# A change to a kernel

A Trainium2 kernel in raw Bass. Each change is traced through the code before it is run; then its result is given, and at the end why.

## The inputs

From the reference program:

~~~python
D_MODEL = 1024
BATCH = 1
SEQ = 512
DEPTH = 2
N_GROUPS = 4
GROUP_WIDTH = D_MODEL // N_GROUPS
D_MIX = N_GROUPS * GROUP_WIDTH
HEAD_DIM = 64
N_HEADS_G = GROUP_WIDTH // HEAD_DIM
RWKV_LORA = 32
RWKV_DECAY_SCALE = math.exp(-0.5)
RWKV_LNX_EPS = 64e-5
RWKV_IN = 3 * GROUP_WIDTH + 2 * RWKV_LORA
RWKV_COLS = RWKV_IN + GROUP_WIDTH
BRANCH_COLS = 4 * GROUP_WIDTH
W_IN_COLS = RWKV_COLS + 3 * BRANCH_COLS
CONV_WIDTH = 3
MOBA_BLOCK = 256
MOBA_TOPK = 3
MOBA_QBLOCK = 128
RET_CHUNK = 128
REL_BUCKETS = 32
REL_MAX_DIST = 128
NORM_EPS = 1e-6
kernel_name = "hymba_style_rwkv7_conv_moba_retnet_hybrid"
_drawn_inputs = setup_inputs
def setup_inputs(seed: int = 0) -> dict:
    key = jax.random.key(seed)
    ks = jax.random.split(key, 17)
    f32 = jnp.float32
    nrm = lambda k, shape: jax.random.normal(k, shape, f32)
    G, L = GROUP_WIDTH, RWKV_LORA
    return {
        "x": nrm(ks[0], (BATCH, SEQ, D_MODEL)),
        "norm_w": 1.0 + 0.02 * nrm(ks[1], (DEPTH, D_MODEL)),
        "w_in": nrm(ks[2], (DEPTH, D_MODEL, W_IN_COLS)) * D_MODEL ** -0.5,
        "w_out": nrm(ks[3], (DEPTH, D_MIX, D_MODEL)) * D_MIX ** -0.5,
        "rwkv_mu": jax.random.uniform(ks[4], (DEPTH, RWKV_IN), f32),
        "rwkv_w0": 0.5 * nrm(ks[5], (DEPTH, G)),
        "rwkv_w2": nrm(ks[6], (DEPTH, L, G)) * 0.5 * L ** -0.5,
        "rwkv_a0": 0.5 * nrm(ks[7], (DEPTH, G)),
        "rwkv_a2": nrm(ks[8], (DEPTH, L, G)) * 0.5 * L ** -0.5,
        "rwkv_k_k": 0.85 + 0.05 * nrm(ks[9], (DEPTH, G)),
        "rwkv_k_a": 1.0 + 0.05 * nrm(ks[10], (DEPTH, G)),
        "rwkv_r_k": 0.1 * nrm(ks[11], (DEPTH, N_HEADS_G, HEAD_DIM)),
        "rwkv_lnx_w": 1.0 + 0.02 * nrm(ks[12], (DEPTH, G)),
        "rwkv_lnx_b": 0.02 * nrm(ks[13], (DEPTH, G)),
        "conv_w": nrm(ks[14], (DEPTH, CONV_WIDTH, G)) * CONV_WIDTH ** -0.5,
        "rel_bias": 0.5 * nrm(ks[15], (REL_BUCKETS, N_HEADS_G)),
        "final_norm_w": 1.0 + 0.02 * nrm(ks[16], (D_MODEL,)),
    }
def setup_inputs(seed=0):
    import zlib
    import numpy as np
    out = dict(_drawn_inputs(seed))
    spreads = {}
    factors = {'rwkv_k_k': 8.0,
     'rwkv_lnx_w': 6.953,
     'rwkv_lnx_b': 6.882,
     'final_norm_w': 8.165,
     'rel_bias': 3.522}
    for name, (base, spread) in spreads.items():
        noise = np.random.default_rng([zlib.crc32(name.encode()), seed]).standard_normal(out[name].shape)
        drawn = base * np.exp(spread * noise) if base else spread * noise
        out[name] = __import__('jax').numpy.asarray(drawn.astype(out[name].dtype))
    for name, factor in factors.items():
        out[name] = (out[name] * factor).astype(out[name].dtype)
    return out
~~~

## The kernel

This version passes the check below. Parts that the changes do not touch are left out, as marked.

~~~python
import math
from contextlib import ExitStack
import numpy as np
import concourse.bass as bass
from concourse import mybir
F32 = mybir.dt.float32
F32R = mybir.dt.float32r
I32 = mybir.dt.int32
U8 = mybir.dt.uint8
ALU = mybir.AluOpType
ACT = mybir.ActivationFunctionType
AX_X = mybir.AxisListType.X
P = 128
DEPTH = 2
T = 512
D = 1024
G = 256
HEADS = 4
N = 64
NT = T // P
KT = D // P
CH = 64
NCH = T // CH
MATS = NT * HEADS
# ... lines 25 to 27 left out
NORM_EPS = 1e-6
LNX_EPS = 64e-5
MASKED = -1e30
BLK = 16
RAW, HI, LO = 2, 4, 4
DIST = T + P
PITCH = CH * CH + CH
# ... lines 35 to 41 left out
TILES = ["k0", "k1", "wa", "r0", "r1", "v0", "v1", "rwkv_g0", "rwkv_g1",
# ... lines 43 to 55 left out
    return sum(high_on_pool(j) == on_pool for j in range(i))
MU, W0, A0, KKP, KAP, RKP, LNW, LNB, CONVW = 0, 7, 9, 11, 13, 15, 17, 19, 21
N_ROWS = 27
# ... lines 59 to 65 stand in the diff
for _n, _w in CONSTS:
    COL[_n] = (_at, _at + _w)
# ... lines 68 to 77 left out
    out, at = [], 0
# ... lines 79 to 84 left out
def layer_steps():
    s = [("k_pair",)]
    s += [("shift", "k0"), ("shift", "k1"), ("kk_input",), ("shift", "wa"), ("shift", "r0"), ("kk_square",),
          ("kk_norm",), ("kk_unit", 0), ("lora_tanh",), ("shift", "r1"), ("kk_unit", 1), ("lora",), ("shift", "v0"), ("decay_scan",), ("shift", "v1"),
          ("decay_exp",), ("factors", 0), ("gate", "rwkv", 0), ("factors", 1), ("gate", "rwkv", 1), ("factors", 2)]
    s += [("copy", "rq0"), ("copy", "rq1"), ("bonus",), ("rotate", "rq0"),
# ... lines 91 to 109 stand in the diff
        if c % 2:
            mid[12 + c].insert(0, ("chain", c))
    after[9] += [("ret_root",), ("ret_recip", 0)]
    for u in range(UNITS + 1):
        if u > 0:
            mid[11 + 2 * u].append(("attend_turn", u - 1))
            after[11 + 2 * u].append(("attend_values", u - 1))
            if u % 3 == 0:
                after[11 + 2 * u].append(("attend_out", u // 3 - 1))
        if u in (1, 2, 3):
            after[11 + 2 * u].append(("chain", 2 * u))
# ... lines 121 to 128 stand in the diff
                    (26, ("ln_scale", 0)), (27, ("ln_scale", 1)), (28, ("rwkv_finish", 0))]:
        after[i].append(step)
    for i in range(slots):
        step, job = last[i // 2], project_name(last[i // 2])
        s += [("quarter", job, 2 * (i % 2))] + mid[i] + [("quarter", job, 2 * (i % 2) + 1)]
        if i < slots - 1:
            s += [step] * (i % 2) + after[i]
# ... lines 136 to 142 stand in the diff
        return f"{step[1]}_g{step[2]}"
    if kind in ("conv_c", "conv_h", "conv_b"):
        return {"conv_c": "cc", "conv_h": "ch", "conv_b": "cb"}[kind] + str(step[1])
# ... lines 146 to 149 left out
def bank_jobs():
    turns = [(f"h{t}{a}", 4 + (2 * t + a) % 4, 1) for t in range(NT) for a in range(2)]
    pro = [("nw0", 2, 0), ("nw1", 3, 0)] + turns + [("params0", 4, 1), ("params1", 5, 1)]
    layer = []
    projections = []
    def proj(name, readers, bank=None):
# ... lines 156 to 163 left out
    for step in STEPS:
        kind = step[0]
# ... lines 166 to 188 left out
        elif kind == "wide":
            if step[1] == 0:
                proj(f"wide{step[2]}", 2, step[2])
        elif kind == "inverse_x":
            layer += [(f"x{BLK}_0", 5, 1), (f"x{BLK}_1", 6, 1)]
# ... lines 194 to 202 stand in the diff
            layer += [(f"s{step[1]}_{hh}", 2 + hh, 1) for hh in range(2)]
        elif kind == "attend_turn":
            layer += [(f"pt{step[1]}_{hh}", 2 + hh, 1) for hh in range(2)]
# ... lines 206 to 216 left out
        elif kind == "chunk_y1":
            layer += [("y0", 5, 1), ("y1", 6, 2)]
# ... lines 219 to 229 stand in the diff
            layer += [("ret_ms0", 2, 1), ("ret_ms1", 3, 1)]
        elif kind == "out":
            if step[1] % 4 == 0:
# ... lines 233 to 236 left out
def trunk_kernel(nc, x, norm_w, w_in, w_out, rwkv_mu, rwkv_w0, rwkv_w2, rwkv_a0, rwkv_a2, rwkv_k_k,
# ... lines 238 to 246 left out
        for name, bank, readers in names:
# ... lines 248 to 253 left out
        bank, nf, nr, readers = place[part, name]
# ... lines 255 to 258 left out
    with ExitStack() as ctx:
        def sb(name, shape, dt=F32):
            return ctx.enter_context(nc.sbuf_tensor(name, shape, dt))
        bank = [ctx.enter_context(nc.psum_tensor(f"bank{i}", [P, 512], F32)) for i in range(8)]
        XY = sb("x_or_y", [P, KT, T])
# ... lines 264 to 279 left out
        stat_hi = sb("stat_hi", [P, 2, T], F32R)
# ... lines 281 to 283 left out
        def page(i, n=1):
            return pages[:, i * PG:(i + n - 1) * PG + 1024]
        def pair(i):
            return page(i).rearrange("p (a t) -> p a t", a=2)
        def half(i, j):
            return pages[:, i * PG + 512 * j:i * PG + 512 * (j + 1)]
        def const(name):
            a, b = COL[name]
            return cst[:, a:b]
        ident, head_mean = const("ident"), const("head_mean")
        one, norm_eps, lnx_eps = (units[:, i:i + 1] for i in range(3))
        R, K, V, TH, TA, KN, PI = (pair(i) for i in (0, 1, 2, 3, 4, 5, 7))
        Pd = pages[:, 6 * PG:7 * PG].rearrange("p (a c t) -> p a c t", a=2, c=NCH)
        AR = pages[:, 8 * PG:8 * PG + 2048].rearrange("p (x a t) -> p x a t", x=2, a=2)
# ... lines 298 to 302 left out
        rows = {n: page(i).rearrange("p (t c) -> p t c", t=NT)
# ... lines 304 to 309 left out
        RQ, RK = pair(21), pair(22)
# ... lines 311 to 320 left out
        eps_page = page(10)
        norm_next = page(2)
        row_sum, row_scale, row_max = small[:, 0:4], small[:, 4:8], small[:, 20:24]
        mean_sq, root, rms = small[:, 8:12], small[:, 12:16], small[:, 16:20]
# ... lines 325 to 337 stand in the diff
            if name not in sem:
                sem[name] = ctx.enter_context(nc.semaphore(name))
            return sem[name]
        bank_full = [s(f"bank{i}_full") for i in range(8)]
        bank_read = [s(f"bank{i}_read") for i in range(8)]
        SIGNALS = {
# ... lines 344 to 350 stand in the diff
            "ret_high": 2, "ret_split": 2, "ln_high": 2, "ln_split": 2, "eye_set": 1, "half_used": 2, "half_split": 2,
        }
        def at(name, layer, n=None):
            return s(name), layer * SIGNALS[name] + (SIGNALS[name] if n is None else n)
        def full(job, layer):
            b, nf, _, _ = locate(job, layer)
            return bank_full[b], nf + 1
        def read(job, layer, n=None):
            b, _, nr, readers = locate(job, layer)
            return bank_read[b], nr + (readers if n is None else n)
        def ps(job, layer):
            return bank[locate(job, layer)[0]]
        def done(job, layer):
            return bank_read[locate(job, layer)[0]]
        def head_rows(hh):
            return slice(64 * hh, 64 * hh + 64)
# ... lines 367 to 392 left out
        block = ctx.enter_context(nc.Block())
        @block.sync
        def _(sp):
# ... lines 396 to 400 left out
            def load_weights(i):
# ... lines 402 to 408 left out
                else:
                    a, pair = divmod(j - len(TILES), 4)
# ... lines 411 to 553 left out
        def _(pe):
            mm = pe.matmul
            def begin(job, layer):
                b, nf, nr, _ = locate(job, layer)
                if nr > 0:
                    pe.wait_ge(bank_read[b], nr)
                return bank[b]
            def end(ins, job, layer):
                ins.then_inc(bank_full[locate(job, layer)[0]], 1)
# ... lines 563 to 584 left out
            for layer in range(DEPTH):
# ... lines 586 to 827 left out
                def chunk_b():
                    pe.wait_ge(*at("v_centred", layer))
                    banks = [begin(f"b{odd}", layer) for odd in range(2)]
# ... lines 831 to 836 left out
                def chunk_uw():
# ... lines 838 to 858 left out
                def chunk_q():
# ... lines 860 to 862 left out
                def by_chunk(what):
                    U, W = UW[:, :, 0, :], UW[:, :, 1, :]
                    banks = [begin(f"{what}{c}", layer) for c in range(2)]
# ... lines 866 to 886 left out
                def chain(c):
# ... lines 888 to 891 left out
                    else:
                        pe.wait_ge(*read(f"chain{c - 1}", layer))
# ... lines 894 to 899 left out
                def chunk_y():
                    pe.wait_ge(*read(f"chain{NCH - 2}", layer))
                    for c in range(2):
                        pe.wait_ge(*read(f"q{c}", layer))
                    for p in range(2):
                        for t in range(NT):
                            for hh in range(2):
                                for c in range(2):
                                    n, r, o = 2 * t + c, head_rows(hh), head_rows(hh ^ c)
                                    if n > 0:
                                        ins = mm(ps(f"y{c}", layer)[o, (p * NT + t) * CH:(p * NT + t + 1) * CH], ST[r, p, n, :],
# ... lines 911 to 956 stand in the diff
                        split_mean(f"var{p}", p)
                def ret_stat():
# ... lines 959 to 961 left out
                def out_rows(q, ts):
                    i = layer * len(STREAM) + len(TILES) + q
                    a, pair = divmod(q, 4)
                    hi, lo = (w[:, i % n].rearrange("p k c -> p (k c)") for w, n in ((w_hi, HI), (w_lo, LO)))
                    pe.wait_ge(s("w_split"), i + 1)
                    for j in range(2):
                        k = Y_ORDER[2 * pair + j]
                        wc = slice(j * T, (j + 1) * T)
                        if a == 0:
                            pe.wait_ge(*at("y_split", layer, 2 * pair + j + 1))
# ... lines 972 to 997 left out
                    out_rows(7, [3])
                run = dict(k_pair=k_pair, quarter=quarter, wide=wide, shift=shift, copy=copy, gate=gate, conv_c=conv_c, conv_h=conv_h,
# ... lines 1000 to 1006 stand in the diff
                        run[name](*args)
        @block.scalar
        def _(act):
# ... lines 1010 to 1017 left out
            for two in (0, 2):
                for t in (two, two + 1):
                    act.wait_ge(s(f"x_loaded{t}"), 16)
                    go(page(12), page(17 + t), ACT.Square, scale=D ** -0.5, accum_out=mean_sq[:, t:t + 1]).then_inc(s("x_mean"), 1)
# ... lines 1022 to 1025 left out
                if two == 0:
                    act.wait_ge(*raw_in(1, 0))
                    go(w_hi[:, 1, 0:KT // 2, :], raw_of(1, slice(0, KT // 2), P), ACT.Copy).then_inc(s("w_high_first"), 1)
# ... lines 1029 to 1042 left out
            for layer in range(DEPTH):
# ... lines 1044 to 1082 left out
                def decay_exp():
# ... lines 1084 to 1147 left out
                def inverse_eye():
# ... lines 1149 to 1156 left out
                def inverse_y():
# ... lines 1158 to 1160 left out
                def inverse_yt():
# ... lines 1162 to 1166 left out
                def corner_t():
# ... lines 1168 to 1193 left out
                def conv_c(p):
# ... lines 1195 to 1197 left out
                    go(CU[:, p, 2:T + 2], ps(f"cc{p}", layer)[:, :], ACT.Copy).then_inc(done(f"cc{p}", layer), 1)
                    weight_high(f"cc{p}", layer)
                def chunk_b():
# ... lines 1201 to 1205 left out
                def chunk_uw():
# ... lines 1207 to 1211 left out
                def chunk_y():
                    act.wait_ge(*at("y_ret", layer))
                    for c in range(2):
                        act.wait_ge(*full(f"y{c}", layer))
                        rows_to, rows_from = (slice(0, P), slice(0, P)) if c == 0 else (head_rows(0), head_rows(1))
                        go(y_chunks[rows_to, :, c, :], ps(f"y{c}", layer)[rows_from, :].rearrange("p (n i) -> p n i", i=CH), ACT.Copy)\
                            .then_inc(done(f"y{c}", layer), 1)
# ... lines 1219 to 1234 stand in the diff
                        .then_inc(s("ln_affine"), 1)
                def ln_square():
                    for p in range(2):
                        for c in range(2):
                            act.wait_ge(*read(f"y{c}", layer))
                        act.wait_ge(*full(f"ret_ms{p}", layer))
                        go(stat_hi[:, p, :], Y1[:, p, :], ACT.Square).then_inc(s("ln_high"), 1)
                        go(LNS[:, p, :], Y1[:, p, :], ACT.Square).then_inc(s("ln_sq"), 1)
# ... lines 1243 to 1246 left out
                def ret_root():
                    for p in range(2):
                        act.wait_ge(*read(f"ret_ms{p}", layer))
                        go(RSQ[:, p, :], RSQ[:, p, :], ACT.Sqrt).then_inc(s("ret_root"), 1)
# ... lines 1251 to 1292 left out
                run = dict(wide=wide, wide_out=wide_out, shift=shift, kk_input=kk_input, kk_norm=kk_norm, lora_tanh=lora_tanh, lora=lora, factors=factors,
                           decay_exp=decay_exp, gate=gate, copy=copy, to_rows=to_rows,
                           inverse_eye=inverse_eye, inverse_y=inverse_y, inverse_yt=inverse_yt, corner_t=corner_t, attend_scores=attend_scores, attend_turn=attend_turn, conv_c=conv_c, conv_h=conv_h, conv_b=conv_b, chunk_b=chunk_b,
                           chunk_uw=chunk_uw, chunk_y=chunk_y, retain_state=retain_state, retain_out=retain_out,
# ... lines 1297 to 1301 left out
        def _(dve):
            tt, ts, stt = dve.tensor_tensor, dve.tensor_scalar, dve.scalar_tensor_tensor
# ... lines 1304 to 1346 left out
            dve.tensor_copy(mean_r[:, :], head_mean).then_inc(s("mean_r"), 1)
            for layer in range(DEPTH):
                def pads():
                    dve.memset(Pd[:, :, :, 0:1], 1.0).then_inc(s("pads"), 1)
                def shift(job):
# ... lines 1352 to 1356 left out
                    if job == "wa":
                        tt(WSUM, b[0:n, :], WLOW, ALU.add).then_inc(done(job, layer), 1)
# ... lines 1359 to 1365 left out
                        .then_inc(done(job, layer), 1)
                    if layer == 0 and job in ("k0", "k1"):
# ... lines 1368 to 1375 stand in the diff
                    if layer == 0:
                        bias_runs(2)
                def kk_unit(p):
                    dve.wait_ge(*read(f"kk{p}", layer))
                    link(ts(KN[:, p, :], KN[:, p, :], 1e-12, None, ALU.max))
                    link(dve.reciprocal(KN[:, p, :], KN[:, p, :]))
                    stt(KN[:, p, :], K[:, p, :], par[:, layer, KKP + p:KKP + p + 1], KN[:, p, :], ALU.mult, ALU.mult).then_inc(s("kk_unit"), 1)
                def decay_scan():
# ... lines 1384 to 1386 left out
                    for p in range(2):
                        dve.tensor_tensor_scan(TH[:, p, :], const("chunk_reset"), TH[:, p, :], 0.0, ALU.mult, ALU.add).then_inc(s("decay_sum"), 1)
                def factors(part):
                    flat = Pd.rearrange("p a c t -> p (a c) t")
                    chunks = lambda v: v.rearrange("p a (c t) -> p (a c) t", t=CH)
                    def placed(to, a, b, name):
                        to, a, b = (v.rearrange("p (b o x) t -> p b o x t", o=2, x=2) for v in (chunks(to), a, b))
                        tt(to[:, :, 0], a[:, :, 0], b[:, :, 0], ALU.mult).then_inc(s(name), 1)
                        for x in range(2):
                            tt(to[:, :, 1, 1 - x], a[:, :, 1, x], b[:, :, 1, x], ALU.mult).then_inc(s(name), 1)
# ... lines 1397 to 1422 left out
                def bonus():
# ... lines 1424 to 1431 left out
                def scores(t):
                    for hh in range(2):
                        job = f"scores{t}{hh}"
                        dve.wait_ge(*full(job, layer))
                        tt(SC[:, slot(t, hh):slot(t, hh) + 3:2, :], ps(job, layer)[:, :].rearrange("p (a c) -> p a c", a=2),
                           const("score_mask").unsqueeze(1).to_broadcast([P, 2, 256]), ALU.mult).then_inc(done(job, layer), 1)
                def block_rows(part):
# ... lines 1439 to 1449 left out
                    if part == 2:
                        reduced.then_inc(s("blocks_done"), 1)
                        dve.wait_ge(*at("blocks_done", layer))
                        dve.tensor_copy(TT_blk, T_blk.rearrange("p i j -> p j i")).then_inc(s("blocks_turned"), 1)
                def inverse_x():
                    dve.wait_ge(*at("eye_set", layer))
                    for g in range(2):
                        dve.wait_ge(*full(f"x{BLK}_{g}", layer))
# ... lines 1458 to 1463 stand in the diff
                        for r in range(2):
                            ins = dve.tensor_copy(Xq[quarter_rows(r, 1), c], b[quarter_rows(r, 1)])
                        ins.then_inc(done(f"corner_x{c}", layer), 1)
                def rotate(job):
# ... lines 1468 to 1477 left out
                    tt(dst, dst, raw, ALU.add).then_inc(s("rotated"), 1)
# ... lines 1479 to 1543 left out
                def queries():
                    rho = AR[:, 1].rearrange("p a (b o x i) -> p a b o x i", o=2, x=2, i=CH)
                    for c in range(2):
                        dve.wait_ge(*full(f"q{c}", layer))
                        q = ps(f"q{c}", layer)[:, :].rearrange("p (a b o i) -> p a b o i", a=2, o=2, i=N)
                        for odd in range(2):
                            to = rho[:, :, :, odd, c ^ odd, :]
                            ins = tt(to, to, q[:, :, :, odd, :], ALU.add)
                        ins.then_inc(done(f"q{c}", layer), 1)
                def chain(c):
                    dve.wait_ge(*full(f"chain{c}", layer))
# ... lines 1555 to 1557 left out
                    ins.then_inc(done(f"chain{c}", layer), 1)
                def chunk_y():
                    dve.wait_ge(*full("y1", layer))
                    dve.tensor_copy(y_chunks[head_rows(1), :, 1, :], ps("y1", layer)[head_rows(0), :].rearrange("p (n i) -> p n i", i=CH)).then_inc(done("y1", layer), 1)
                def wide_out(t):
                    decay = const("k_decay").rearrange("p (h t) -> p t h", h=HEADS)
                    c = wide_column("rv0", layer)
# ... lines 1565 to 1585 stand in the diff
                        dve.wait_ge(*read(f"rows_v{p}", layer))
                    link(dve.tensor_reduce(v_sum[:, :], by_head, AX_X, ALU.add))
                    stt(by_head, v_sum[:, :].unsqueeze(2).to_broadcast([P, MATS, N]), -1.0 / N, by_head, ALU.mult, ALU.add).then_inc(s("v_centred"), 1)
                def ret_stat():
# ... lines 1590 to 1596 stand in the diff
                    v = RSQ[:, p, a * T // 2:(a + 1) * T // 2]
                    mark(dve.reciprocal(v, v))
# ... lines 1599 to 1605 stand in the diff
                    p, a = divmod(i, 2)
                    dve.wait_ge(*read(f"var{p}", layer))
                    v = LNS[:, p, a * T // 2:(a + 1) * T // 2]
                    mark(dve.reciprocal(v, v))
                def ln_scale(p):
                    dve.wait_ge(s("dve_step"), n_step[0])
                    y = Y1[:, p, :]
                    tt(y, y, LNS[:, p, :], ALU.mult).then_inc(s("ln_scaled"), 1)
                def rwkv_finish(p):
                    dve.wait_ge(*at("ln_affine", layer, p + 1))
                    link(tt(Y1[:, p, :], Y1[:, p, :], R[:, p, :], ALU.add))
                    finish_tile(p, Y1[:, p, :]).then_inc(s("y_rwkv"), 1)
                def split_y(k):
                    dve.wait_ge(*at("y_hi", layer, Y_ORDER.index(k) + 1))
                    tt(act_lo[:, k, :], XY[:, k, :], act_hi[:, k, :].bitcast(F32), ALU.subtract).then_inc(s("y_split"), 1)
                def add_out(a, t):
                    dve.wait_ge(*full(f"o{a}_{t}", layer))
                    dve.wait_ge(s(f"x_back{t}"), 16 * (layer + 1))
                    tt(XY[:, 2 * t + a, :], XY[:, 2 * t + a, :], ps(f"o{a}_{t}", layer)[:, :], ALU.add).then_inc(done(f"o{a}_{t}", layer), 1)
# ... lines 1625 to 1635 left out
                def row_norm(t):
                    invert_root(t, layer + 1)
                    dve.wait_ge(*read(f"o1_{t}", layer))
                    stt(h_rows(t, 1), XY[:, 2 * t + 1, :], rms[:, t:t + 1], norm_next[:, T:2 * T], ALU.mult, ALU.mult).then_inc(s("h_rows1"), 1)
# ... lines 1640 to 1656 left out
                run = dict(shift=shift, kk_input=kk_input, ret_low=lambda: stat_low("ret", RSQ),
                           ln_square=lambda: stat_low("ln", LNS), kk_unit=kk_unit, decay_scan=decay_scan, factors=factors, bonus=bonus,
# ... lines 1659 to 1665 stand in the diff
                    if name in run:
                        run[name](*args)
def shape_constants():
    c = {}
# ... lines 1670 to 1676 stand in the diff
    gamma = 1.0 - 2.0 ** (-5.0 - np.arange(HEADS))
    pos = np.arange(T)
    c["k_decay"] = np.stack([gamma[h] ** -(kb * P + i.astype(np.float64)) * N ** -0.5 for h in range(HEADS) for kb in range(NT)], axis=1)
    c["chunk_reset"] = np.tile(pos % CH != 0, (P, 1))
    theta = (1.0 / (10000.0 ** np.linspace(0.0, 1.0, N // 2, dtype=np.float32))).astype(np.float32)
# ... lines 1682 to 1688 stand in the diff
def bucket_runs():
    dist = T - 1 - np.arange(T)
# ... lines 1691 to 1698 left out
def kernel(**inputs):
# ... lines 1700 to 1704 left out
    def give(name, a):
        a = _np.ascontiguousarray(a)
        arrays[f"in_{name}_dram"] = a
        args.append(nc.dram_tensor(f"in_{name}_dram", a.shape, mybir.dt.from_np(a.dtype), kind="ExternalInput").ap())
# ... lines 1709 to 1712 left out
    args.append(nc.dram_tensor("x_scratch", (NT, P, D), F32, kind="Internal").ap())
    args.append(nc.dram_tensor("bias_scratch", (HEADS, P, DIST + 1), F32, kind="Internal").ap())
    for n in ("a_scratch", "t_scratch", "tt_scratch"):
        args.append(nc.dram_tensor(n, (2 * MATS, PITCH), F32, kind="Internal").ap())
    args.append(nc.dram_tensor("out_0_dram", (1, T, D), F32, kind="ExternalOutput").ap())
# ... lines 1718 to 1720 left out
~~~

## The check

Each version is built for the chip and then run in the instruction-level simulator with its race detector on. The run must end, and the outputs must be finite and agree with the reference within bounds. A version can fail by a data race, a semaphore race, a deadlock, NaN or inf, wrong values, a read of memory that it has not written, or a refusal by the build. The simulator fills memory that was never written with NaN and refuses most reads of bytes that still belong to an earlier tile.

## Change 1, to the kernel above

~~~diff
--- before.py
+++ after.py
@@ -59,7 +59,7 @@
 MU_ROW = {"r0": 0, "r1": 1, "k0": 2, "k1": 3, "v0": 4, "v1": 5, "wa": 6}
 MUC, HW0, HA0, KA2, KA1 = 0, 7, 9, 11, 13
 N_DER = 15
-CONSTS = [("ident", 128), ("head_mean", 128), ("causal", 128),
+CONSTS = [("ident", 128), ("head_mean", 128),
           ("score_mask", 256), ("eye64", 64), ("k_decay", 16),
           ("chunk_reset", 512), ("cos", 512), ("sin", 512)]
 COL, _at = {}, 0
@@ -91,19 +91,19 @@
           ("copy", "rk0"), ("rotate", "rq1"), ("scores", 0), ("scores", 1), ("copy", "rk1"), ("rotate", "rk0"), ("to_rows", "v"), ("scores", 2),
           ("scores", 3), ("wide", 0, 0), ("wide", 0, 1), ("rotate", "rk1"), ("wide", 0, 2), ("wide", 0, 3),
           ("to_rows", "kap"), ("to_rows", "bet"), ("block_rows", 0), ("wide", 1, 0), ("wide", 1, 1), ("wide_out", 0), ("wide_out", 1),
-          ("to_rows", "alp"), ("block_rows", 1), ("wide", 1, 2), ("wide", 1, 3), ("wide_out", 2), ("wide_out", 3), ("to_rows", "rk"),
+          ("to_rows", "alp"), ("block_rows", 1), ("wide", 1, 2), ("wide", 1, 3), ("wide_out", 2), ("centre_v",), ("wide_out", 3), ("to_rows", "rk"),
           ("block_rows", 2)]
     last = [("gate", "ret", 0), ("gate", "ret", 1)] + [("copy", j) for j in ("mq0", "mk0", "mq1", "mk1")] + [("gate", "moba", 0), ("gate", "moba", 1)]
     last += [("conv_c", 0), ("conv_c", 1), ("conv_h", 0), ("conv_h", 1), ("conv_b", 0), ("conv_b", 1), ("gate", "conv", 0), ("gate", "conv", 1)]
     slots = 2 * len(last)
     mid, after = [[] for _ in range(slots)], [[] for _ in range(slots)]
-    after[0] += [("retain_state",), ("retain_scores", 0), ("retain_scores", 1)]
-    after[1] += [("centre_v",), ("inverse_eye",)]
-    after[2] += [("retain_values",), ("retain_out", 0), ("retain_out", 1)]
-    after[5] += [("ret_low",)]
-    for i, step in [(INV0, ("inverse_x",)), (INV0, ("chunk_b",)),
-                    (INV0 + 1, ("inverse_y",)), (INV0 + 1, ("inverse_yt",)),
-                    (INV0 + 3, ("corner_x",)), (INV0 + 4, ("corner_t",)), (9, ("ret_stat",)), (10, ("chunk_uw",)),
+    after[0] += [("retain_state",), ("retain_scores",)]
+    after[1] += [("retain_sum",), ("inverse_eye",)]
+    after[2] += [("retain_inner",), ("chunk_b",)]
+    after[7] += [("ret_low",)]
+    for i, step in [(INV0, ("inverse_x",)), (INV0, ("retain_past",)), (INV0, ("retain_out", 0)),
+                    (INV0 + 1, ("inverse_y",)), (INV0 + 1, ("inverse_yt",)), (INV0 + 1, ("retain_out", 1)),
+                    (INV0 + 2, ("corner_x",)), (INV0 + 3, ("corner_t",)), (9, ("ret_stat",)), (10, ("chunk_uw",)),
                     (11, ("chunk_gh",)), (17, ("chunk_y1",)), (21, ("ln_square",)), (22, ("ln_var",))]:
         mid[i].append(step)
     for c in range(1, NCH - 1):
@@ -121,8 +121,7 @@
         if u < UNITS:
             (after[11 + 2 * u] if u else mid[10]).append(("attend_scores", u))
             (mid[12 + 2 * u] if u else after[11]).append(("attend_norm", u))
-    mid[15].insert(1, ("chunk_q",))
-    mid[16].append(("queries",))
+    mid[15][1:1] = [("chunk_q",), ("queries",)]
     after[19].append(("chunk_y",))
     for i, step in [(10, ("ret_recip", 1)), (11, ("ret_recip", 2)), (12, ("ret_recip", 3)), (13, ("ret_finish", 0)), (14, ("ret_finish", 1)),
                     (21, ("conv_taps", 0)), (24, ("conv_taps", 1)), (22, ("ln_recip", 0)), (23, ("ln_recip", 1)), (25, ("ln_recip", 2)), (26, ("ln_recip", 3)),
@@ -136,7 +135,7 @@
     s += [("split_y", k) for k in Y_ORDER[:4]] + [("rwkv_finish", 1), ("split_y", 0), last[-1], ("conv_out", 0), ("split_y", 1), ("conv_out", 1)]
     s += [("split_y", k) for k in Y_ORDER[6:]] + [("out", q) for q in range(5)] + [("out_end",)]
     return s
-INV0 = 4
+INV0 = 5
 def project_name(step):
     kind = step[0]
     if kind == "gate":
@@ -194,9 +193,9 @@
         elif kind == "inverse_y":
             layer += [(f"y{BLK}_0", 5, 1), (f"y{BLK}_1", 6, 1)]
         elif kind == "inverse_yt":
-            layer += [(f"yt{BLK}_0", 7, 1), (f"yt{BLK}_1", 2, 1)]
+            layer += [(f"yt{BLK}_0", 2, 1), (f"yt{BLK}_1", 3, 1)]
         elif kind == "corner_x":
-            layer += [("corner_x0", 6, 1), ("corner_x1", 7, 1)]
+            layer += [("corner_x0", 5, 1), ("corner_x1", 6, 1)]
         elif kind == "corner_t":
             layer += [("corner_t0", 5, 1), ("corner_t1", 6, 1)]
         elif kind == "attend_scores":
@@ -219,11 +218,11 @@
         elif kind == "chain":
             layer.append((f"chain{step[1]}", 7, 1))
         elif kind == "retain_scores":
-            layer += [(f"rs{2 * step[1] + hh}", (2, 5)[step[1]] + hh, 1) for hh in range(2)]
-        elif kind == "retain_values":
+            layer += [("rs0", 5, 1), ("rs1", 6, 1)]
+        elif kind == "retain_inner":
             layer += [("ret_y0", 4, 1), ("ret_y1", 7, 1)]
         elif kind == "retain_state":
-            layer.append(("ret_state", 4, 1))
+            layer += [("ret_state0", 4, 1), ("ret_state1", 7, 1)]
         elif kind == "ln_var":
             layer += [("var0", 7, 1), ("var1", 5, 1)]
         elif kind == "ret_stat":
@@ -325,13 +324,13 @@
         first_sq, sq_base = small[:, 28:32], small[:, 32:36]
         UW = pages[:, 21 * PG:21 * PG + 2048].rearrange("p (m x i) -> p m x i", m=MATS, x=2)
         GT, HP, ST = (page(i).rearrange("p (a c i) -> p a c i", a=2, c=NCH) for i in (5, 3, 6))
-        RSB = (pair(1), XY[:, 2:4])
+        RSB = pair(1)
         PB, PT = pair(1), pair(10)
         Y1 = pair(24)
         y_chunks = page(24).rearrange("p (n c i) -> p n c i", c=2, i=CH)
         CU = pages[:, 23 * PG:24 * PG].rearrange("p (a t) -> p a t", a=2)
         CA = pair(12)
-        RST = half(24, 1)[:, 0:2 * 3 * N].rearrange("p (a c i) -> p a c i", a=2, c=NT - 1)
+        RST = page(24).rearrange("p (a c i) -> p a c i", a=2, c=NCH)
         LNS, RY, RSQ = pair(11), pair(8), pair(24)
         sem = {}
         def s(name):
@@ -344,7 +343,7 @@
             "root": NT, "rms": NT, "h_rows0": NT, "h_rows1": NT, "h_hi": 2 * NT, "out_used": len(OUT_EARLY),
             "sq_first": NT, "sq_base": 1, "sq_last": NT, "h_weighted": NT,
             "kk_sq": 2, "kk_unit": 2, "lora_in": 2, "lora_copied": 1, "decay_sum": 2,
-            "decay_exp": 4, "beta": 1, "kappa": 1, "alpha": 3, "rho": 3, "rkv": 2, "pads": 1, "blocks_done": 1, "blocks_turned": 1, "ret_prefix": 1, "conv_tap": 2, "ln_scaled": 2, "ln_affine": 2,
+            "decay_exp": 4, "beta": 1, "kappa": 1, "alpha": 3, "rho": 3, "rkv": 2, "pads": 1, "blocks_done": 1, "blocks_turned": 1, "ret_prefix": 1, "ret_inner": 1, "conv_tap": 2, "ln_scaled": 2, "ln_affine": 2,
             "rotated": 4, "logit_max": 16, "prob": 16, "prob_norm": 16, "first_state": 1, "ln_sq": 2,
             "ret_sq": 2, "ret_root": 2, "y_hi": KT, "y_split": KT, "y_conv": 2, "y_ret": 2, "y_rwkv": 2,
             "conv_pad": 1, "wa_scaled": 1, "wa_mixed": 1, "v_centred": 1, "kk_high": 2, "kk_split": 2, "rkv_high": 2, "rkv_split": 2,
@@ -911,46 +910,49 @@
                                                  AR[r, 1, p, chunk_place(n) * CH:(chunk_place(n) + 1) * CH], start=False, stop=True, skip_group_check=True)
                                     if p == 1 and t == NT - 1 and hh == 1:
                                         end(ins, f"y{c}", layer)
+                RET_ORDER = [(p, t, hh, c) for p in range(2) for t in range(NT) for hh in range(2) for c in range(2)]
+                def block(p, t):
+                    return slice((p * NT + t) * CH, (p * NT + t + 1) * CH)
+                def chunk(t, c):
+                    return slice(t * P + c * CH, t * P + (c + 1) * CH)
                 def retain_state():
                     for t in range(NT):
                         pe.wait_ge(*read(f"wide{t}", layer))
                     for q in range(2):
                         pe.wait_ge(*read(f"rows_rk{q}", layer))
-                    b = begin("ret_state", layer)
-                    for h in range(HEADS):
-                        hs = slice(h * N, (h + 1) * N)
-                        for c in range(NT - 1):
-                            ins = mm(b[64 * (h % 2):64 * (h % 2) + 64, (h // 2 * (NT - 1) + c) * N:(h // 2 * (NT - 1) + c + 1) * N],
-                                     rows["rk"][:, c, hs], rows["rv"][:, c, hs], start=True, stop=True)
-                    end(ins, "ret_state", layer)
-                def retain_scores(p):
-                    banks = [begin(f"rs{2 * p + hh}", layer) for hh in range(2)]
-                    for c in range(NT):
-                        ts = slice(c * P, (c + 1) * P)
-                        for hh in range(2):
-                            hr = slice(64 * hh, 64 * hh + 64)
-                            ins = mm(banks[hh][:, ts], RK[hr, p, ts], RQ[hr, p, ts], start=True, stop=True)
-                            if c == NT - 1:
-                                end(ins, f"rs{2 * p + hh}", layer)
-                def retain_values():
+                    banks = [begin(f"ret_state{c}", layer) for c in range(2)]
+                    for p, t, hh, c in RET_ORDER:
+                        if (t, c) != (NT - 1, 1):
+                            r, hs = head_rows(c), slice((2 * p + hh) * N, (2 * p + hh + 1) * N)
+                            ins = mm(banks[c][head_rows(hh), block(p, t)], rows["rk"][r, t, hs], rows["rv"][r, t, hs], start=True, stop=True)
+                            if (p, t, hh) == (1, NT - 1 - c, 1):
+                                end(ins, f"ret_state{c}", layer)
+                def retain_scores():
+                    banks = [begin(f"rs{hh}", layer) for hh in range(2)]
+                    for p, t, hh, c in RET_ORDER:
+                        r, ts = head_rows(hh), chunk(t, c)
+                        ins = mm(banks[hh][head_rows(c), block(p, t)], RK[r, p, ts], RQ[r, p, ts], start=True, stop=True)
+                        if (p, t, c) == (1, NT - 1, 1):
+                            end(ins, f"rs{hh}", layer)
+                def retain_inner():
+                    for hh in range(2):
+                        pe.wait_ge(*read(f"rs{hh}", layer))
+                    banks = [begin(f"ret_y{c}", layer) for c in range(2)]
+                    for p, t, hh, c in RET_ORDER:
+                        r, hs = head_rows(c), slice((2 * p + hh) * N, (2 * p + hh + 1) * N)
+                        ins = mm(banks[c][head_rows(hh ^ c), block(p, t)], rows["rv"][r, t, hs], RSB[r, hh, block(p, t)],
+                                 start=p + t == 0, stop=t + c == 0, skip_group_check=True)
+                    ins.then_inc(s("ret_inner"), 1)
+                def retain_past():
                     pe.wait_ge(*at("ret_prefix", layer))
-                    banks = [begin(f"ret_y{p}", layer) for p in range(2)]
-                    for p in range(2):
-                        for c in range(1, NT):
-                            ts = slice(c * P, (c + 1) * P)
-                            for hh in range(2):
-                                hr = head_rows(hh)
-                                mm(banks[p][hr, ts], RST[hr, p, c - 1, :], RQ[hr, p, ts], start=c == 1, stop=False, skip_group_check=True)
-                    for p in range(2):
-                        for hh in range(2):
-                            pe.wait_ge(*read(f"rs{2 * p + hh}", layer))
-                        for c in range(NT):
-                            ts = slice(c * P, (c + 1) * P)
-                            for hh in range(2):
-                                h = 2 * p + hh
-                                ins = mm(banks[p][head_rows(hh), ts], rows["rv"][:, c, h * N:(h + 1) * N], RSB[p][:, hh, ts],
-                                         start=False, stop=c == NT - 1, skip_group_check=True)
-                        end(ins, f"ret_y{p}", layer)
+                    pe.wait_ge(*at("ret_inner", layer))
+                    for p, t, hh, c in RET_ORDER:
+                        if t + c > 0:
+                            r = head_rows(hh)
+                            ins = mm(ps(f"ret_y{c}", layer)[head_rows(hh ^ c), block(p, t)], RST[r, p, 2 * t + c - 1, :], RQ[r, p, chunk(t, c)],
+                                     start=False, stop=True, skip_group_check=True)
+                        if (p, t, hh) == (1, NT - 1, 1):
+                            end(ins, f"ret_y{c}", layer)
                 def ln_var():
                     for p in range(2):
                         pe.wait_ge(*at("ln_split", layer, p + 1))
@@ -1000,7 +1002,7 @@
                            conv_b=conv_b, kk_square=kk_square, lora=lora, bonus=bonus, to_rows=to_rows, scores=scores,
                            inverse_x=inverse_x, inverse_y=inverse_y, inverse_yt=inverse_yt, corner_x=corner_x, corner_t=corner_t, attend_scores=attend_scores,
                            attend_turn=attend_turn, attend_values=attend_values, chunk_b=chunk_b, chunk_uw=chunk_uw, chunk_gh=chunk_gh, chunk_q=chunk_q, chunk_y1=chunk_y1,
-                           chain=chain, chunk_y=chunk_y, retain_state=retain_state, retain_scores=retain_scores, retain_values=retain_values,
+                           chain=chain, chunk_y=chunk_y, retain_state=retain_state, retain_scores=retain_scores, retain_inner=retain_inner, retain_past=retain_past,
                            ln_var=ln_var, ret_stat=ret_stat, out=out, out_end=out_end)
                 for name, *args in STEPS:
                     if name in run:
@@ -1219,16 +1221,27 @@
                 def retain_state():
                     if layer == 0:
                         act.wait_ge(s("const_b"), 16 * 6)
-                    act.wait_ge(*full("ret_state", layer))
                     act.wait_ge(*at("rotated", layer))
-                    go(RST, ps("ret_state", layer)[:, 0:2 * (NT - 1) * N].rearrange("p (a c i) -> p a c i", a=2, c=NT - 1), ACT.Copy)\
-                        .then_inc(done("ret_state", layer), 1)
-                def retain_out(p):
-                    act.wait_ge(*full(f"ret_y{p}", layer))
-                    act.wait_ge(*full(f"bonus{p}", layer))
-                    go(stat_hi[:, p, :], ps(f"ret_y{p}", layer)[:, :], ACT.Square).then_inc(s("ret_high"), 1)
-                    go(RSQ[:, p, :], ps(f"ret_y{p}", layer)[:, :], ACT.Square).then_inc(s("ret_sq"), 1)
-                    go(RY[:, p, :], ps(f"ret_y{p}", layer)[:, :], ACT.Copy).then_inc(done(f"ret_y{p}", layer), 1)
+                    states = RST.rearrange("p a (t x) i -> p a t x i", x=2)
+                    for c in range(2):
+                        act.wait_ge(*full(f"ret_state{c}", layer))
+                        go(states[:, :, 0:NT - c, c, :], ps(f"ret_state{c}", layer)[:, :].rearrange("p (a t i) -> p a t i", a=2, i=N)[:, :, 0:NT - c], ACT.Copy)\
+                            .then_inc(done(f"ret_state{c}", layer), 1)
+                def retain_out(c):
+                    def chunks(v):
+                        return v.rearrange("p a (t x i) -> p a t x i", x=2, i=CH)[:, :, :, c, :]
+                    for i in range(2):
+                        act.wait_ge(*full(f"ret_y{i}", layer))
+                        act.wait_ge(*full(f"bonus{i}", layer))
+                    y = ps(f"ret_y{c}", layer)[:, :].rearrange("p (a t i) -> p a t i", a=2, i=CH)
+                    go(chunks(stat_hi), y, ACT.Square).then_inc(s("ret_high"), 1)
+                    go(chunks(RSQ), y, ACT.Square).then_inc(s("ret_sq"), 1)
+                    if c == 0:
+                        ins = go(chunks(RY), y, ACT.Copy)
+                    else:
+                        go(chunks(RY)[head_rows(0)], y[head_rows(1)], ACT.Copy)
+                        ins = go(chunks(RY)[head_rows(1)], y[head_rows(0)], ACT.Copy)
+                    ins.then_inc(done(f"ret_y{c}", layer), 1)
                 def ln_scale(p):
                     act.wait_ge(*at("ln_scaled", layer, p + 1))
                     go(Y1[:, p, :], Y1[:, p, :], ACT.Identity, scale=par[:, layer, LNW + p:LNW + p + 1], bias=par[:, layer, LNB + p:LNB + p + 1])\
@@ -1368,8 +1381,9 @@
                         bias_runs(int(job[1]))
                 def stat_low(what, square):
                     for p in range(2):
-                        dve.wait_ge(*at(f"{what}_high", layer, p + 1))
-                        dve.wait_ge(*at({"kk": "kk_sq", "rkv": "rkv", "ret": "ret_sq", "ln": "ln_sq"}[what], layer, p + 1))
+                        n = 2 if what == "ret" else p + 1
+                        dve.wait_ge(*at(f"{what}_high", layer, n))
+                        dve.wait_ge(*at({"kk": "kk_sq", "rkv": "rkv", "ret": "ret_sq", "ln": "ln_sq"}[what], layer, n))
                         tt(stat_lo[:, p, :], square[:, p, :], stat_hi[:, p, :].bitcast(F32), ALU.subtract).then_inc(s(f"{what}_split"), 1)
                 def kk_input():
                     stat_low("kk", KN)
@@ -1458,6 +1472,8 @@
                         dve.copy_predicated(Xe[:, g], lmask[:, :].unsqueeze(1).to_broadcast([P, 2 * HEADS, CH]),
                                             ps(f"x{BLK}_{g}", layer)[:, :].rearrange("p (j c) -> p j c", j=2 * HEADS)).then_inc(done(f"x{BLK}_{g}", layer), 1)
                 def corner_x():
+                    if layer > 0:
+                        dve.wait_ge(s("x_spill"), 16 * NT * layer)
                     for c in range(2):
                         dve.wait_ge(*full(f"corner_x{c}", layer))
                         b = ps(f"corner_x{c}", layer)[:, 0:256].rearrange("p (j c) -> p j c", j=2 * HEADS)
@@ -1565,21 +1581,21 @@
                     dve.wait_ge(*read(f"wide{t}", layer, 1))
                     tt(rows["rv"][:, t, :].rearrange("p (h n) -> p h n", h=HEADS), ps(f"wide{t}", layer)[:, c:c + G].rearrange("p (h n) -> p h n", h=HEADS),
                        decay[:, t, :].unsqueeze(2).to_broadcast([P, HEADS, N]), ALU.mult).then_inc(done(f"wide{t}", layer), 1)
-                def retain_state():
-                    dve.wait_ge(*read("ret_state", layer))
-                    for c in range(1, NT - 1):
-                        ins = tt(RST[:, :, c, :], RST[:, :, c, :], RST[:, :, c - 1, :], ALU.add)
-                        if c < NT - 2:
+                def retain_sum():
+                    for c in range(2):
+                        dve.wait_ge(*read(f"ret_state{c}", layer))
+                    for n in range(1, NCH - 1):
+                        ins = tt(RST[:, :, n, :], RST[:, :, n, :], RST[:, :, n - 1, :], ALU.add)
+                        if n < NCH - 2:
                             link(ins)
                     ins.then_inc(s("ret_prefix"), 1)
-                def retain_scores(p):
-                    if layer > 0 and p == 1:
-                        dve.wait_ge(s("x_spill"), 16 * NT * layer)
+                def retain_scores():
+                    causal = const("score_mask")[:, CH:2 * CH].unsqueeze(1).to_broadcast([P, NCH, CH])
                     for hh in range(2):
-                        job = f"rs{2 * p + hh}"
+                        job = f"rs{hh}"
                         dve.wait_ge(*full(job, layer))
-                        tt(RSB[p][:, hh, :].rearrange("p (c t) -> p c t", c=NT), ps(job, layer)[:, :].rearrange("p (c t) -> p c t", c=NT),
-                           const("causal").unsqueeze(1).to_broadcast([P, NT, P]), ALU.mult).then_inc(done(job, layer), 1)
+                        tt(RSB[:, hh, :].rearrange("p (n t) -> p n t", t=CH), ps(job, layer)[:, :].rearrange("p (n t) -> p n t", t=CH), causal, ALU.mult)\
+                            .then_inc(done(job, layer), 1)
                 def centre_v():
                     by_head = rows["v"].rearrange("p t (h n) -> p (t h) n", n=N)
                     for p in range(2):
@@ -1590,7 +1606,12 @@
                     dve.wait_ge(s("ret_eps"), 16 * (layer + 1))
                     for p in range(2):
                         dve.wait_ge(*full(f"ret_ms{p}", layer))
-                        tt(RSQ[:, p, :], ps(f"ret_ms{p}", layer)[:, :], eps_page[:, p * T:(p + 1) * T], ALU.add).then_inc(done(f"ret_ms{p}", layer), 1)
+                        to, ms, eps = (v.rearrange("p (t x i) -> p t x i", x=2, i=CH) for v in (RSQ[:, p, :], ps(f"ret_ms{p}", layer)[:, :], eps_page[:, p * T:(p + 1) * T]))
+                        tt(to[:, :, 0], ms[:, :, 0], eps[:, :, 0], ALU.add)
+                        for half_to in range(2):
+                            o, r = head_rows(half_to), head_rows(1 - half_to)
+                            ins = tt(to[o, :, 1], ms[r, :, 1], eps[r, :, 1], ALU.add)
+                        ins.then_inc(done(f"ret_ms{p}", layer), 1)
                 def ret_recip(i):
                     p, a = divmod(i, 2)
                     dve.wait_ge(*at("ret_root", layer, p + 1))
@@ -1599,7 +1620,8 @@
                 def ret_finish(p):
                     if p == 0:
                         dve.wait_ge(s("dve_step"), n_step[0])
-                    dve.wait_ge(*read(f"ret_y{p}", layer))
+                    for c in range(2):
+                        dve.wait_ge(*read(f"ret_y{c}", layer))
                     link(tt(RY[:, p, :], RY[:, p, :], RSQ[:, p, :], ALU.mult))
                     finish_tile(6 + p, RY[:, p, :]).then_inc(s("y_ret"), 1)
                 def ln_recip(i):
@@ -1659,7 +1681,7 @@
                            gate=gate, scores=scores, block_rows=block_rows, inverse_x=inverse_x, corner_x=corner_x, rotate=rotate,
                            attend_scores=attend_scores, attend_norm=attend_norm, attend_out=attend_out, conv_c=conv_c, conv_h=conv_h, conv_taps=conv_taps, conv_b=conv_b,
                            conv_out=conv_out, chunk_gh=chunk_gh, queries=queries, chain=chain, chunk_y=chunk_y,
-                           wide_out=wide_out, retain_state=retain_state, retain_scores=retain_scores, centre_v=centre_v, ret_stat=ret_stat, ret_recip=ret_recip, ret_finish=ret_finish,
+                           wide_out=wide_out, retain_sum=retain_sum, retain_scores=retain_scores, centre_v=centre_v, ret_stat=ret_stat, ret_recip=ret_recip, ret_finish=ret_finish,
                            ln_recip=ln_recip, ln_scale=ln_scale, rwkv_finish=rwkv_finish, split_y=split_y,
                            out=out, out_end=out_end, decay_exp=pads)
                 for name, *args in STEPS:
@@ -1670,7 +1692,6 @@
     i = np.arange(P)
     c["ident"] = np.eye(P)
     c["head_mean"] = (i[:, None] // N == i[None, :] // N) / N
-    c["causal"] = i[:, None] <= i[None, :]
     a, b = np.arange(P)[:, None] % CH, np.arange(CH)[None, :]
     c["score_mask"] = np.concatenate([a < b, a <= b, a < b, a <= b], axis=1)
     c["eye64"] = a == b
@@ -1682,7 +1703,8 @@
     angle = (pos.astype(np.float32)[None, :] * theta[:, None]).astype(np.float32).astype(np.float64)
     angle = angle[(i % N) // 2]
     c["cos"], c["sin"] = np.cos(angle), np.sin(angle) * np.where(i % 2, 1.0, -1.0)[:, None]
-    ret_eps = np.concatenate([NORM_EPS * gamma[2 * p + i[:, None] // N] ** (-2.0 * pos[None, :]) for p in range(2)], axis=1)
+    half_of = i[:, None] // N ^ pos[None, :] // CH % 2
+    ret_eps = np.concatenate([NORM_EPS * gamma[2 * p + half_of] ** (-2.0 * pos[None, :]) for p in range(2)], axis=1)
     consts = np.concatenate([np.asarray(c[n], np.float32) for n, _ in CONSTS], axis=1)
     level_masks = ((a // (2 * BLK) == b // (2 * BLK)) & (a // BLK % 2 == 1) & (b // BLK % 2 == 0)).astype(np.int32)
     return consts, level_masks, ret_eps.astype(np.float32)
~~~

### Trace

1. Diff, in order.
- `CONSTS` loses `causal`; later columns of `cst` move down 128.
- Steps: `centre_v` moves up; `retain_*` split into state, scores, sum, inner, past, out; `chunk_b` moves to `after[2]`; `ret_low` to `after[7]`; `INV0` 4 to 5; `queries` directly behind `chunk_q`.
- Banks: yt on 2,3; corner_x on 5,6; rs0/rs1 on 5,6; ret_y0/1 and ret_state0/1 on 4,7.
- `RSB` is pair(1) only; `RST` becomes all of page 24; signal `ret_inner` is new.
- PE: four retention functions over 64-token chunks. ACT: `retain_state`, `retain_out(c)`. DVE: `stat_low`, `corner_x` (x_spill wait), `retain_sum`, `retain_scores`, `ret_stat`, `ret_finish`.
- Host: `ret_eps` is indexed by `half_of`.

2. `retain_state`, PE. `RET_ORDER` nests p,t,hh,c. First trip (0,0,0,0): K rows 0-63, output bank 4 partitions 0-63, columns 0-63. Trip (0,0,0,1): K rows 64-127, bank 7. Row tile c always goes to bank c, so two row tiles never share a bank. The skip is (t,c)=(3,1). Ends fall at (1,3,1,0) and (1,2,1,1), each the last matmul actually issued in its bank. Every block has `start=True` and is a single matmul, so clearing bits loses no sum.

3. `retain_state`, ACT. `states[:, :, 0:NT - c, c, :]` takes t=0..3 for c=0 and t=0..2 for c=1: chunks n=0,2,4,6 and 1,3,5. Chunk 7 stays unwritten by this step. `retain_sum` runs n=1..6, and `retain_past` reads `2 * t + c - 1`, at most 6. No read touches chunk 7. The DVE sum waits for both ret_state reads and links each dependent add.

4. Page 24's first half is now written at `after[0]`. Could an earlier user still hold it? ACT waits `at("rotated", layer)`, all four rotations. In layer 1 the old Y1 user is `rwkv_finish` on DVE, earlier in that queue than the layer 1 rotations, and its output was needed downstream, so that wait orders it. Other users of page 24 are in left-out lines.

5. `retain_scores`. PE: row tile hh to bank hh, output rows `head_rows(c)`, end at (1,3,hh,1), the last for each hh. DVE multiplies by `score_mask[:, 64:128]`, which is `a <= b` with a = partition mod 64: source s on partitions, target t on columns, the causal relation. `RSB[:, hh, :]` has the 512 bytes-columns that the bank gives, viewed [8,64]. The bytes are those of the old `RSB[0]`, at the same point in the steps.

6. `retain_inner`. Output `banks[c][head_rows(hh ^ c), block]`, K rows `head_rows(c)` for both rv and RSB: partitions agree. Row tile c again goes only to bank c. `start=p + t == 0` is true once per (hh,c), so once per bank and half; the Trainium skill's PSUM page says that clears the bits of the bank over the written quadrants only. The two halves are different quadrants, so neither clears the other; t>0 or p=1 blocks find clear bits and overwrite.

7. `retain_past`. Row tile is now hh, output half hh^c, bank c. Inner wrote bank 7 half 1 (hh=0,c=1) from row tile 1; past writes it from row tile 0. Could two row tiles collide in one bank and quadrant? `pe.wait_ge(*at("ret_inner", layer))` sits on the last inner matmul, and the tensor engine page states matmuls complete in program order, so inner has finished. Within past, hh=0 and hh=1 take opposite halves of a bank, which is the diagonal arrangement measured clean only across quadrants; the quadrants do differ here. The bits are set, so the result accumulates. Block n=0 gets no past. Ends at (1,3,1,0) and (1,3,1,1).

8. `retain_out(c)` writes RSQ on page 24, the bytes of RST. It waits full on both ret_y0 and ret_y1 before either copy, so the last RST read is over. stat_hi is guarded by both bonus waits. For c=1, RY halves are exchanged by two ACT copies with the increment on the second; PSUM 64-127 to SBUF 0-63 is legal lane movement of the kind `chunk_y` does. RSQ and stat_hi keep exchanged halves for odd chunks.

9. Does the exchange get undone for the statistics? `head_mean` averages within a half, so ret_ms is exchanged too. `ret_stat` writes `to[o, :, 1]` from `ms[r]` and `eps[r]`, r the other half. `half_of` parses as (i//64) ^ ((pos//64)%2), so eps carries the gamma of the head really held there. In0 is PSUM and in1 SBUF, with one start partition. The three writes cover even columns and both odd halves; the last increments, on an in-order engine.

10. Counts: ret_high 2, ret_sq 2 (one per c), and `stat_low` waits n=2 because each c touches both p. ret_state and ret_y each get one read increment, matching readers 1. `ret_finish` waits for both ret_y reads. `ret_prefix` and `ret_inner` get one per layer.

11. Deadlock over banks 4 and 7, held from `after[2]` to retain_out at `mid[5]`/`mid[6]`. Printed jobs between: inverse_x 5,6; inverse_y 5,6; yt 2,3. yt was moved off 7. corner_x at `mid[7]` follows. The banks of chunk_b lie in left-out lines; a 4 or 7 there would stall PE in `begin`. ret_prefix comes from DVE at `after[1]`, with no backward dependence.

12. RQ now lives to `mid[5]`. The mq0 copy is emitted after slot 5's second quarter, which PE issues after `retain_past`; its bank_full signal therefore follows the read. ACT's chunk_b output at `after[2]` goes to bytes not printed. UW covers pages 21-22, where RQ is, but the printed name that writes it is chunk_uw at `mid[10]`.

13. x_spill: RSB no longer uses XY, so the DVE wait went to `corner_x` ahead of the Xq copies. Whether Xe or the ACT inverse buffers lie in XY, and what ACT waits on, is left out. Xe is first set by ACT `inverse_eye`, and DVE waits `eye_set`, so DVE inherits any ACT wait.

14. `centre_v` runs before wide_out 3. It waits `rows_v` reads, produced by the earlier `to_rows v`. `chunk_b` still waits v_centred. `queries` after `chunk_q` waits full(q), issued by PE in the preceding step; chunk_y1 and chunk_y come later.

15. `chunks(stat_hi)` calls rearrange on a whole tensor rather than a slice; the same method is a normal tensor operation.

16. Weighing. No printed line fails. The riskiest new access is the RSQ overwrite of RST, closed by the two full waits in `retain_out`; next, past accumulating from the other row tile, closed by `ret_inner`. The remaining doubt is chunk_b's hidden bank and destination and the moved x_spill wait. The version is expected to pass.

Verdict before the run: it passes the check (chance of passing: 77 in 100).

### Result

The version passed the check. It also gave the right result on a Trainium2 chip.

## Why change 1 passed

A near version failed with a data race:

~~~text
PsumBankConflict: PSUM bank conflict (core 0): PE WRITE(bank7) and the earlier PE WRITE(bank7) both use PSUM bank 7, partitions 64-95, and nothing orders them: the earlier instruction is PE instruction #737 and engine PE is only synchronized with PE instructions through #695. PSUM collision: two Tensor Engine matmuls from different row tiles (stationary operands at SBUF partitions 64 and 0, tiling mode 64x64) write the same PSUM bank quadrant (partitions 64-127 and 64-127) without ordering. The PE array runs different row tiles of one tiling mode concurrently; on trn2 this is NRT error 1004 (PSUM_COLLISION) at 4 or more fp32 columns per matmul and silently wrong sums at 1-2 columns.
[cut]
~~~

From that version to this one (the hunks that bear on the fault; 3 others are left out):

~~~diff
--- before.py
+++ after.py
@@ -344,5 +344,5 @@
             "sq_first": NT, "sq_base": 1, "sq_last": NT, "h_weighted": NT,
             "kk_sq": 2, "kk_unit": 2, "lora_in": 2, "lora_copied": 1, "decay_sum": 2,
-            "decay_exp": 4, "beta": 1, "kappa": 1, "alpha": 3, "rho": 3, "rkv": 2, "pads": 1, "blocks_done": 1, "blocks_turned": 1, "ret_prefix": 1, "conv_tap": 2, "ln_scaled": 2, "ln_affine": 2,
+            "decay_exp": 4, "beta": 1, "kappa": 1, "alpha": 3, "rho": 3, "rkv": 2, "pads": 1, "blocks_done": 1, "blocks_turned": 1, "ret_prefix": 1, "ret_inner": 1, "conv_tap": 2, "ln_scaled": 2, "ln_affine": 2,
             "rotated": 4, "logit_max": 16, "prob": 16, "prob_norm": 16, "first_state": 1, "ln_sq": 2,
             "ret_sq": 2, "ret_root": 2, "y_hi": KT, "y_split": KT, "y_conv": 2, "y_ret": 2, "y_rwkv": 2,
@@ -941,8 +941,10 @@
                     for p, t, hh, c in RET_ORDER:
                         r, hs = head_rows(c), slice((2 * p + hh) * N, (2 * p + hh + 1) * N)
-                        mm(banks[c][head_rows(hh ^ c), block(p, t)], rows["rv"][r, t, hs], RSB[r, hh, block(p, t)],
-                           start=p + t == 0, stop=t + c == 0, skip_group_check=True)
+                        ins = mm(banks[c][head_rows(hh ^ c), block(p, t)], rows["rv"][r, t, hs], RSB[r, hh, block(p, t)],
+                                 start=p + t == 0, stop=t + c == 0, skip_group_check=True)
+                    ins.then_inc(s("ret_inner"), 1)
                 def retain_past():
                     pe.wait_ge(*at("ret_prefix", layer))
+                    pe.wait_ge(*at("ret_inner", layer))
                     for p, t, hh, c in RET_ORDER:
                         if t + c > 0:
~~~

The weak spot is the handover from `retain_inner` to `retain_past`, which accumulate into the same banks from different row tiles. In `retain_inner` the stationary rows are `head_rows(c)`; in `retain_past` they are `head_rows(hh)`. For hh=0, c=1 both write bank 7, half hh^c=1, partitions 64-127: first from rows starting at 64, then from rows starting at 0.

The passing version puts `ins.then_inc(s("ret_inner"), 1)` on the last inner matmul and `pe.wait_ge(*at("ret_inner", layer))` ahead of the first past one. The near version lacks both. Its wait on `ret_prefix` covers DVE's running sum, not the inner matmuls. The message fits: bank 7, stationary partitions 64 and 0, partitions 64-127, PE synchronized with itself only through #695 while the earlier write is #737. It does not name the functions, so the pair is likely an hh=0, c=1 inner matmul and the first past one, (0,0,0,1).

The rule is in the message and on the Trainium skill's PSUM page: different row tiles may not write one bank and quadrant at the same time, and software must order them. Within each function one row tile serves each bank quadrant, so no further wait is needed there.

The trace in hindsight. Step 7 decided it: it picked the hh=0, c=1 block in bank 7, half 1, row tile 1 against row tile 0, and closed it with the `ret_inner` wait, the very line the near version lacks. One clause of step 7 claims too much: the PSUM page measured different quadrants of one bank clean for pairs of different engines, and for two row tiles it measured only the collision within one quadrant, so it is the passing runs that bear out the two halves within `retain_past`. Recounted: ends at (1,3,1,0) and (1,2,1,1) for the states, at (1,3,1,0) and (1,3,1,1) for `retain_past`, and a highest RST index of 6.

Steps 4, 11, 12 and 13 rested partly on left-out lines: other users of page 24, the banks and destination of `chunk_b`, and what lies in `XY`. The simulator pass settles these for the simulator's checks, and the correct chip run shows no harm in that run.

To carry over. When a PSUM accumulation is split into two matmul passes that slice the contraction rows differently, list the row tile per bank and quadrant in each pass. Where it changes, look for a wait or an explicit drain on TensorE that covers the first pass's last matmul, since queue order is not enough across row tiles of one tiling mode.
